# A change to a kernel

A Trainium2 kernel in raw Bass. Each change is traced through the code before it is run; then its result is given, and at the end why.

## The inputs

From the reference program:

~~~python
D_MODEL = 2048
BATCH = 1
SEQ = 256
DEPTH = 1
N_HEADS = 16
QK_NOPE_DIM = 128
QK_ROPE_DIM = 64
QK_HEAD_DIM = QK_NOPE_DIM + QK_ROPE_DIM
V_HEAD_DIM = 128
Q_LORA_RANK = 512
KV_LORA_RANK = 512
ROPE_THETA = 10000.0
Q_BLOCK = 128
POOL_WINDOWS = (2, 4, 8, 16)
POOL_GROUPS = 4
POOL_GROUP_DIM = D_MODEL // 8
POOL_WIDTH = POOL_GROUPS * POOL_GROUP_DIM
N_BRANCHES = 2
D_FF = (8 * D_MODEL + 3 * 256 - 1) // (3 * 256) * 256
EPS = 1e-6
IN_SPLITS = (Q_LORA_RANK, KV_LORA_RANK, QK_ROPE_DIM, POOL_WIDTH, N_BRANCHES * D_MODEL)
D_IN = sum(IN_SPLITS)
CHUNK = 64
SB_HEADS = 8
SB_HEAD_DIM = 128
SB_WIDTH = SB_HEADS * SB_HEAD_DIM
SGU_GROUPS = 8
SGU_GROUP_DIM = 128
SGU_WIDTH = SGU_GROUPS * SGU_GROUP_DIM
SGU_LEN = 128
D_FF_2 = 4 * D_MODEL
IN_COLS = 3 * SB_WIDTH + 2 * SGU_WIDTH + 2 * D_MODEL
_drawn_inputs = setup_inputs
def setup_inputs(seed=0):
    out = dict(first_inputs(seed))
    for name, value in second_inputs(seed + 1).items():
        if name != "x":
            out[name + "_2"] = value
    return out
def setup_inputs(seed=0):
    import zlib
    import numpy as np
    out = dict(_drawn_inputs(seed))
    spreads = {}
    factors = {'attn_norm_g': 4.413,
     'b_gate': 8.0,
     'q_a_norm_g': 8.0,
     'kv_a_norm_g': 8.0,
     'q_norm_g': 8.0,
     'k_norm_g': 8.0,
     'pool_scale': 14.532,
     'ffn_norm_g': 12.816,
     'g_q_2': 200.0,
     'g_k_2': 200.0,
     'sgu_ln_g_2': 38.384,
     'sgu_ln_b_2': 200.0,
     'b_spatial_2': 31.616,
     'g_mix_2': 5.24,
     'g_ff_2': 8.0}
    for name, (base, spread) in spreads.items():
        noise = np.random.default_rng([zlib.crc32(name.encode()), seed]).standard_normal(out[name].shape)
        drawn = base * np.exp(spread * noise) if base else spread * noise
        out[name] = __import__('jax').numpy.asarray(drawn.astype(out[name].dtype))
    for name, factor in factors.items():
        out[name] = (out[name] * factor).astype(out[name].dtype)
    return out
~~~

## The kernel

This version passes the check below. Parts that the changes do not touch are left out, as marked.

~~~python
import numpy as np
import concourse.bass as bass
from concourse import mybir
F32 = mybir.dt.float32
F32R = mybir.dt.float32r
I32 = mybir.dt.int32
ALU = mybir.AluOpType
ACT = mybir.ActivationFunctionType
AX = mybir.AxisListType
P = 128
TOK = 2
S = TOK * P
D = 2048
KC = D // P
N = 512
EPS = 1e-6
Q_RANK, KV_RANK, ROPE, POOL = 512, 512, 64, 1024
NOPE, VDIM, HEADS = 128, 128, 16
QK = NOPE + ROPE
HALF = ROPE // 2
POOL_WINDOWS = (2, 4, 8, 16)
D_FF = 5632
COL_KV = Q_RANK
COL_KR = COL_KV + KV_RANK
COL_POOL = COL_KR + ROPE
COL_GATE = COL_POOL + POOL
PAIRS = HEADS // 2
SM_SCALE = QK ** -0.5
SB = 1024
SB_HEADS = 8
SGU = 1024
GROUPS = 8
CHUNK = 64
D_FF2 = 8192
COL_U = 3 * SB
COL_VS = COL_U + SGU
COL_GATE2 = COL_VS + SGU
SB_SCALE = 128 ** -0.5
RAW = 4
SPLIT = 4
LEAD = 4
LO_CREDIT = 2 * RAW
EVAC_CREDIT = 2
NB1 = D_FF // N
NB2 = D_FF2 // N
T_QK, T_WS, T_US, T_FF2 = NB1, NB1 + 4, NB1 + 5, 7
C_ID, C_CAUSAL, C_AFTER, C_ONES, C_PAST, C_FREQ = 0, 128, 512, 640, 768, 896
C_END = 928
TWO_PI = 2 * np.pi
PI_1 = 6.28125
PI_2 = float(np.float32(np.round((TWO_PI - PI_1) * 2 ** 21) / 2 ** 21))
PI_3 = float(TWO_PI - PI_1 - PI_2)
MAGIC = 1.5 * 2 ** 23
PI_MAX = 3.1415925
FULL = (KC, N)
SHORT = (4, N)
SUB = [FULL, (4, 2 * QK), SHORT]
PLAN = [
    ("in", 1, [FULL, FULL, (KC, P), FULL, FULL]),
    ("pool", 2, [(8, N), (8, N)]),
    ("heads_first", 1, SUB),
    ("heads", (PAIRS - 2) // 2, SUB + SUB),
    ("heads_last", 1, SUB),
    ("attn_o", 1, [(KC - 4, N)] * 2 + [SHORT] * 2 + [FULL] * 2),
    ("out", 1, [FULL] * 4),
    ("ffn_first", 1, [FULL, FULL]),
    ("ffn", NB1 - 2, [FULL, FULL] + [SHORT] * 4),
    ("ffn_last", 1, [FULL, FULL] + [SHORT] * 8),
    ("in2", 1, [FULL] * 10),
    ("gates2", SB_HEADS // 2 - 1, [FULL] * 2),
# ... lines 71 to 77 left out
class At:
    def __init__(self, name, i=0):
        gran = panel = 0
        for stage, turns, panels in PLAN:
            sizes = [k // 2 for k, _ in panels]
            if stage == name:
                break
            gran += turns * sum(sizes)
            panel += turns * len(panels)
        self.i, self.panels = i, panels
        self.gran0, self.panel0 = gran, panel
        self.starts = [sum(sizes[:p]) for p in range(len(sizes) + 1)]
        self.per = self.starts[-1]
        assert turns == 1 or self.per % (2 * RAW) == 0
    def gran(self, p, k=0):
        return self.i * self.per + (self.gran0 + self.starts[p] + k)
    def slot(self, p, k=0):
        return (self.gran0 + self.starts[p] + k) % SPLIT
    def raw_slot(self, p, k=0):
        return (self.gran0 + self.starts[p] + k) // 2 % RAW
    def loads(self, p, k=0):
        return self.i * (16 * self.per // (2 * RAW)) + 16 * ((self.gran0 + self.starts[p] + k) // (2 * RAW) + 1)
    def end(self, p):
        return self.gran(p, self.panels[p][0] // 2)
    def panel(self, p):
        return self.i * len(self.panels) + (self.panel0 + p)
    def pair(self, p):
        return (self.panel0 + p) % 2
def two_blocks(nc, x, positions, attn_norm_g, w_in, b_gate, q_a_norm_g, w_q_b, kv_a_norm_g, w_kv_b,
# ... lines 107 to 111 left out
    def place(name, shape, dtype=F32, offset=None):
        size = 4 * int(np.prod(shape[1:]))
        if offset is None:
            offset = at_byte[0]
            at_byte[0] += (size + 31) // 32 * 32
        return nc.alloc_sbuf_tensor_at(name, shape, dtype, offset=offset)
    xres = place("xres", [P, TOK, D])
    lhs_hi = place("lhs_hi", [P, KC, S], F32R)
    lhs_lo = place("lhs_lo", [P, KC, S], F32R)
    raw = place("raw", [P, RAW, 4, N])
    w_hi = place("w_hi", [P, SPLIT, 2, N], F32R)
    w_lo = place("w_lo", [P, SPLIT, 2, N], F32R)
    mix = place("mix", [P, TOK, 2 * D])
    act_t = place("act_t", [P, KC, S])
    low_at = at_byte[0]
    low_hi = place("low_hi", [P, 8, S], F32R)
    low_lo = place("low_lo", [P, 8, S], F32R)
    qk_t = place("qk_t", [P, 16, S], offset=low_at)
    con = place("con", [P, C_END])
# ... lines 131 to 140 left out
    def part(start, *shape):
        size = int(np.prod(shape))
        ap = arena[:, start:start + size]
        if len(shape) == 2:
            return ap.rearrange("p (a b) -> p a b", a=shape[0])
        if len(shape) == 3:
            return ap.rearrange("p (a b c) -> p a b c", a=shape[0], b=shape[1])
        return ap
# ... lines 149 to 179 left out
    BLOCKS = [(r, f, kq) for r, f in ((1, 2), (2, 3), (4, 6), (5, 7)) for kq in range(3)]
# ... lines 181 to 194 left out
    ws_t = mix[:, 1, 1024:2048].rearrange("p (g i) -> p g i", g=GROUPS)
    w_grp = act_t[:, 8:16, :].rearrange("p (g c) d -> p g c d", g=4)
    gain_rows = act_t[0:KC, 0, 0:P]
    cq_rows = mix[:, :, D:D + N]
    ckv_rows = mix[:, :, D + N:D + 2 * N]
    u_rows = mix[:, :, D + 2 * N:2 * D]
    ident = con[:, C_ID:C_ID + P]
    causal = con[:, C_CAUSAL:C_CAUSAL + 384]
    after = con[:, C_AFTER:C_AFTER + P]
    ones = con[:, C_ONES:C_ONES + P]
    past = con[:, C_PAST:C_PAST + P]
    freq = con[:, C_FREQ:C_FREQ + HALF]
    ss, inv = small[:, 0:8], small[:, 8:16]
    x_inv = small[:, 72:74]
    x_ss = small[:, 74:82].rearrange("p (t b) -> p t b", t=TOK)
    inv_x = small[:, 82:90]
    kr_ss, cq_ss, cq_inv = small[:, 16:18], small[:, 18:20], small[:, 20:22]
    row_max, row_sum, row_inv = small[:, 24:28], small[:, 28:32], small[:, 32:36]
    pos_f = small[:, 36:38]
    ln_mv, ln_inv = small[:, 40:44], small[:, 44:46]
    ln_stats = small[:, 48:72]
    pairs = [nc.alloc_psum_tensor(f"pair{i}", [P, TOK, N], F32) for i in range(2)]
    aux = nc.alloc_psum_tensor("aux", [P, 4, N], F32)
    third = aux[:, 2:4, :]
    sem = nc.alloc_semaphore
    raw_loaded = [sem(f"raw_loaded{r}") for r in range(RAW)]
    hi_ready = sem("hi_ready")
    lo_ready = sem("lo_ready")
    gran_used = sem("gran_used")
    evac_done = sem("evac_done")
    ident_loaded = sem("ident_loaded")
    x_loaded = [sem(f"x_loaded{b}") for b in range(4)]
    x_inv_ready = sem("x_inv_ready")
    gain_turned = sem("gain_turned")
    gain_t_ready = sem("gain_t_ready")
    scaled = sem("scaled")
    loaded = {n: sem("loaded_" + n) for n in (
        "con", "pos", "cols", "cq", "pool", "qk", "bias", "gain", "qk2", "ln", "gain_rows")}
    side_go = sem("side_go")
    bias_used = sem("bias_used")
    sumsq = sem("sumsq")
    ms_ready = sem("ms_ready")
    rms_ready = sem("rms_ready")
    rows_ready = sem("rows_ready")
    turned = sem("turned")
    lhs_hi_ready = sem("lhs_hi_ready")
    lhs_ready = sem("lhs_ready")
    angles = sem("angles")
    sines = sem("sines")
# ... lines 244 to 269 left out
    hid_ready = sem("hid_ready")
    row_flipped = sem("row_flipped")
    row_moved = [sem(f"row_moved{i}") for i in range(2)]
    flipped = sem("flipped")
    moving = sem("moving")
    moved = sem("moved")
    hid_hi_ready = sem("hid_hi_ready")
    moved_taken = sem("moved_taken")
    qk2_sq = sem("qk2_sq")
    gelu_done = sem("gelu_done")
    ln_done = sem("ln_done")
    ws_ready = sem("ws_ready")
    sgu_mm = sem("sgu_mm")
    keys_copied = sem("keys_copied")
    values_copied = sem("values_copied")
    z_done = sem("z_done")
    z_split = sem("z_split")
    z_log = sem("z_log")
    keep_ready = sem("keep_ready")
    tail_done = sem("tail_done")
    log_a = sem("log_a")
    a_exp = sem("a_exp")
    a_ready = sem("a_ready")
    out_done = sem("out_done")
    def hid_rows(low, c0):
        return low[:, c0:c0 + 4, :].rearrange("p c (t a i) -> p (c t) a i", t=TOK, a=4)
    def token_rows(ap):
        return ap.rearrange("(t p) n -> p t n", p=P)
    block = nc.Block()
    with block:
        @block.sync
        def _(sp):
            def load(at, p, w, col, row0=0, groups=None):
                kch, n = at.panels[p]
                for g in range(kch // 4) if groups is None else groups:
                    k = 2 * g
                    sp.wait_ge(lo_ready, at.gran(p, k) + 2)
                    rows = w[bass.ds(row0 + g * 4 * P, 4 * P), bass.ds(col, n)]
                    sp.dma_start(raw[:, at.raw_slot(p, k), :, 0:n],
                                 rows.rearrange("(c p) n -> p c n", p=P)
                                 ).then_inc(raw_loaded[at.raw_slot(p, k)], 16)
            w1, w2 = w_in[0], w_in_2[0]
            at = At("in")
            sp.dma_start(ident, consts[:, C_ID:C_ID + P]).then_inc(ident_loaded, 16)
            for b in range(4):
                blk = slice(b * N, (b + 1) * N)
                sp.dma_start(xres[:, :, blk], token_rows(x[0])[:, :, blk]).then_inc(x_loaded[b], 16)
                if b == 0:
                    sp.dma_start(gain_rows, attn_norm_g[0].rearrange("(c p) -> c p", p=P)
                                 ).then_inc(loaded["gain_rows"], 16)
                load(at, 0, w1, COL_POOL, groups=[b])
            for p, col in enumerate((COL_POOL + N, COL_KR, 0, COL_KV)):
                load(at, p + 1, w1, col)
            with sp.Fori(0, 2) as i:
                for p in range(2):
                    load(At("pool", i), p, w_pool_o[0], i * (2 * N) + p * N)
            def sub(at, p, u):
                load(at, p, w1, u * N + COL_GATE)
                load(at, p + 1, w_q_b[0], u * (2 * QK))
                load(at, p + 2, w_kv_b[0], (u * P) * 4)
            sub(At("heads_first"), 0, 0)
            with sp.Fori(0, (PAIRS - 2) // 2) as i:
                for s in range(2):
                    sub(At("heads", i), 3 * s, i * 2 + (1 + s))
# ... lines 334 to 346 left out
            def ffn_block(at, i):
                load(at, 0, w_ffn_gate[0], i * N + N)
                load(at, 1, w_ffn_up[0], i * N + N)
                for j in range(4):
                    load(at, 2 + j, w_ffn_down[0], j * N, i * N)
            with sp.Fori(0, NB1 - 2) as i:
                ffn_block(At("ffn", i), i)
            ffn_block(At("ffn_last"), NB1 - 2)
# ... lines 355 to 357 left out
            for p in range(10):
                load(At("in2"), p, w2, starts[p // 2] + p % 2 * N)
            with sp.Fori(0, 2) as i:
                for p in range(2):
                    load(At("gates2", i), p, w2, i * (2 * N) + (COL_GATE2 + D + p * N))
            for p in range(2):
                load(At("gates2", 2), p, w2, COL_GATE2 + p * N)
            for p in range(2):
                load(At("gates2_last"), p, w2, COL_GATE2 + (2 + p) * N)
            with sp.Fori(0, 4) as i:
                load(At("mix2", i), 0, w_ob_2[0], i * N)
                load(At("mix2", i), 1, w_oa_2[0], i * N)
            for p in range(4):
                load(At("out2"), p, w_out_2[0], p * N)
            load(At("ffn2_first"), 0, w_ff1_2[0], 0)
            def ffn2_block(at, i):
                load(at, 0, w_ff1_2[0], i * N + N)
                for j in range(4):
                    load(at, 1 + j, w_ff2_2[0], j * N, i * N)
            with sp.Fori(0, NB2 - 2) as i:
                ffn2_block(At("ffn2", i), i)
            ffn2_block(At("ffn2_last"), NB2 - 2)
            for j in range(4):
                load(At("ffn2_last"), 5 + j, w_ff2_2[0], j * N, (NB2 - 1) * N)
            last = At("ffn2_last")
            for j in range(4):
                sp.wait_ge(evac_done, last.panel(5 + j) + 1 + EVAC_CREDIT)
                sp.dma_start(token_rows(out[0])[:, :, j * N:(j + 1) * N],
                             xres[:, :, j * N:(j + 1) * N]).then_inc(out_done, 16)
            sp.wait_ge(out_done, 4 * 16)
        @block.gpsimd
        def _(pool):
            def to_all(dst, row, what):
                pool.dma_start(dst, row.partition_broadcast(P)).then_inc(loaded[what], 16)
            pool.wait_ge(x_loaded[3], 16)
            pool.dma_start(con[:, P:C_END], consts[:, P:C_END]).then_inc(loaded["con"], 16)
            with nc.allow_non_contiguous_dma("a few columns"):
                pool.dma_start(pos_i[:], positions[0].rearrange("(t p) -> p t", p=P)).then_inc(loaded["pos"], 16)
                pool.dma_start(cols[:, 0:8], pool_scale[0].rearrange("g (c p) -> p (g c)", p=P)
                               ).then_inc(loaded["cols"], 16)
                pool.dma_start(cols[:, 8:16], b_spatial_2[0].rearrange("g p -> p g")).then_inc(loaded["cols"], 16)
            to_all(gain_k, k_norm_g[0], "qk")
            to_all(gain_q, q_norm_g[0], "qk")
            to_all(gain_cq, q_a_norm_g[0], "cq")
            to_all(gain_ckv, kv_a_norm_g[0], "cq")
            pool.dma_start(pool_a, pool_mats).then_inc(loaded["pool"], 16)
            pool.dma_start(w_grp, w_pool_grp[0].rearrange("g (c p) d -> p g c d", p=P)
                           ).then_inc(loaded["pool"], 16)
            pool.wait_ge(low_turned, 4)
            nc.gpsimd.memset(mix[:, :, D:2 * D], 1.0).then_inc(mix_ones, 1)
            to_all(bias, b_gate[0, 0:N], "bias")
            with pool.Fori(1, PAIRS) as u:
                pool.wait_ge(bias_used, u)
                to_all(bias, b_gate[0, bass.ds(u * N, N)], "bias")
            def move(b, first=False, src=turn_in, dst=turn_out):
                pool.wait_ge(flipped, b + 1)
                if not first:
                    pool.wait_ge(moved_taken, b)
                pool.sem_inc(moving, 1)
                for f in range(4):
                    for a in range(4):
                        pool.dma_start(dst[f * 32:(f + 1) * 32, a], src[a * 32:(a + 1) * 32, f]
                                       ).then_inc(moved, 16)
            def move_rows(n):
                pool.wait_ge(row_flipped, n + 1)
                if n >= 2:
                    r, f, kq = BLOCKS[n - 2]
                    pool.wait_ge(lhs_ready, 8 * f + 2 * kq + 2)
                for f in range(4):
                    for a in range(4):
                        pool.dma_start(turn_t[n % 2][f * 32:(f + 1) * 32, a],
                                       turn_x[n % 2][a * 32:(a + 1) * 32, f]).then_inc(row_moved[n % 2], 16)
# ... lines 430 to 455 left out
        def _(act):
            def hi(at, p, k0, k1, after_panel=None):
                for k in range(k0, k1):
                    width = at.panels[p][1] if after_panel is None else after_panel
                    act.wait_ge(raw_loaded[at.raw_slot(p, k)], at.loads(p, k))
                    act.wait_ge(gran_used, at.gran(p, k) + 1)
                    h = (at.gran0 + at.starts[p] + k) % 2
                    nc.scalar.activation(w_hi[:, at.slot(p, k), :, 0:width],
                                         raw[:, at.raw_slot(p, k), 2 * h:2 * h + 2, 0:width],
                                         ACT.Copy).then_inc(hi_ready, 1)
            def panel_done(at, p):
                act.wait_ge(gran_used, at.end(p) + SPLIT)
            def root(n_before, dst, src):
                act.wait_ge(ms_ready, n_before + 1)
                nc.scalar.activation(dst, src, ACT.Sqrt).then_inc(rms_ready, 1)
            def squares_of(b, at=None, p=None):
                if at is not None:
                    act.wait_ge(evac_done, at.panel(p) + 1 + EVAC_CREDIT)
                for t in range(TOK):
                    nc.scalar.activation(mix[:, 1, 2 * D - N:2 * D], xres[:, t, b * N:(b + 1) * N],
                                         ACT.Square, accum_out=x_ss[:, t, b:b + 1])
                    act.drain()
                if b == 3:
                    act.sem_inc(sumsq, 1)
            def x_norm(n_roots):
                root(n_roots, x_inv, x_inv)
            def piece(r, p, free=None):
                act.wait_ge(turned, {1: 3, 2: 5, 3: 13, 4: 15, 5: 17}[r] + p)
                if free is not None:
                    act.wait_ge(gran_used, free)
                kq, t = p // 2, p % 2
                nc.scalar.activation(lhs_hi[:, 4 * kq:4 * kq + 4, t * P:(t + 1) * P],
                                     aux[:, p % 4, :].rearrange("p (c t) -> p c t", c=4),
                                     ACT.Copy).then_inc(lhs_hi_ready, 1)
            def pieces(r, kq, free=None):
                piece(r, 2 * kq, free)
                piece(r, 2 * kq + 1, free)
            def scaled_pieces(kq):
                for p in (2 * kq, 2 * kq + 1):
                    t = p % 2
                    act.wait_ge(scaled, p + 1)
                    nc.scalar.activation(lhs_hi[:, 4 * kq:4 * kq + 4, t * P:(t + 1) * P],
                                         mix[:, t, kq * N:(kq + 1) * N].rearrange("p (c t) -> p c t", c=4),
                                         ACT.Copy).then_inc(lhs_hi_ready, 1)
            def moved_block(n, kq, free):
                act.wait_ge(row_moved[n % 2], 256 * (n // 2) + 256)
                act.wait_ge(gran_used, free)
                nc.scalar.activation(hid_rows(lhs_hi, 4 * kq), turn_t[n % 2].rearrange("p a n i -> p n a i"),
                                     ACT.Copy).then_inc(lhs_hi_ready, 2)
            def refill(kq):
                nc.scalar.activation(lhs_hi[:, 4 * kq:4 * kq + 4, :], act_t[:, 4 * kq:4 * kq + 4, :],
                                     ACT.Copy).then_inc(lhs_hi_ready, 1)
            def bridge(r, at, p, nxt, between=None):
                n = BLOCKS.index((r, {1: 2, 2: 3, 4: 6, 5: 7}[r], 0))
                for kq in range(2):
                    hi(at, p, 4 + 2 * kq, 6 + 2 * kq)
                    moved_block(n + kq, kq, at.gran(p, 2 * kq + 2) + SPLIT)
                hi(at, p, 8, 12)
                moved_block(n + 2, 2, at.gran(p, 6) + SPLIT)
                if between is not None:
                    between()
                hi(nxt, 0, 4, 6)
                pieces(r, 3, at.gran(p, 8) + SPLIT)
                hi(nxt, 0, 6, 8)
# ... lines 520 to 537 left out
            def low_squares(p):
                panel_done(at, p)
                for t in range(TOK):
                    nc.scalar.activation(junk, pairs[at.pair(p)][:, t, :], ACT.Square,
                                         scale=x_inv[:, t:t + 1], accum_out=cq_ss[:, t:t + 1])
                    act.drain()
                act.sem_inc(sumsq, 1)
# ... lines 545 to 579 left out
            def turned_low():
                for q in range(4):
                    act.wait_ge(low_turned, q + 1)
                    c0, t = 4 * (q // 2), q % 2
                    nc.scalar.activation(low_hi[:, c0:c0 + 4, t * P:(t + 1) * P],
                                         aux[:, q, :].rearrange("p (c t) -> p c t", c=4),
                                         ACT.Copy).then_inc(low_hi_ready, 1)
            def attend_a(u):
                root(u + 2, inv, inv)
            def attend_b(u):
                act.wait_ge(qk_turned, u)
                nc.scalar.activation(q_tn, aux[:, 0, :].rearrange("p (h t) -> p h t", h=2), ACT.Copy)
                nc.scalar.activation(k_tn, aux[:, 1, :].rearrange("p (h t) -> p h t", h=2), ACT.Copy)
                nc.scalar.activation(q_rope, aux[:, 2, 0:S], ACT.Copy)
                for h in range(2):
                    own = slice(h * ROPE, (h + 1) * ROPE)
                    nc.scalar.activation(k_rope[own, h, :], aux[own, 3, 0:S], ACT.Copy)
                act.drain().then_inc(qk_copied, 1)
            def attend_c(u):
                act.wait_ge(max_ready, u)
                for h in range(2):
                    for t in range(TOK):
                        c = slice(0, P) if t == 0 else slice(P, 3 * P)
                        nc.scalar.activation(probs[:, h, c], probs[:, h, c], ACT.Exp,
                                             bias=row_max[:, 2 * t + h:2 * t + h + 1],
                                             accum_out=row_sum[:, 2 * t + h:2 * t + h + 1])
                act.drain().then_inc(exp_done, 1)
            def attend_d(u):
                act.wait_ge(p_turned, u)
                nc.scalar.activation(p_t, aux[:, 2:4, 0:384], ACT.Copy).then_inc(p_copied, 1)
            def attend_e(u):
                act.wait_ge(av_done, u)
                nc.scalar.activation(act_t[:, bass.ds(u * 2 - 2, 2), :],
                                     aux[:, 0, :].rearrange("p (h t) -> p h t", h=2), ACT.Copy
                                     ).then_inc(av_stored, 1)
            def rows_q(at, p, u):
                panel_done(at, p)
                nc.scalar.activation(squares, pairs[at.pair(p)][:, :, 0:2 * QK].rearrange(
                    "p t (h d) -> p t h d", h=2), ACT.Square).then_inc(q_sq, 1)
            def rows_kv(at, p, u):
                panel_done(at, p)
                kv = pairs[at.pair(p)][:].rearrange("p t (h d) -> p t h d", h=2)
                act.wait_ge(q_sq, u * 2 + 2)
                nc.scalar.activation(squares[:, :, :, 0:NOPE], kv[:, :, :, 0:NOPE], ACT.Square)
                nc.scalar.activation(v_rows, kv[:, :, :, NOPE:NOPE + VDIM], ACT.Copy)
                act.drain().then_inc(kv_sq, 1)
# ... lines 626 to 683 left out
            squares_of(3, at, 3)
            def hid_turn(b, c0=0, first=0):
                act.wait_ge(moved, (b + first) * 256 + 256)
                nc.scalar.activation(hid_rows(low_hi, c0), turn_out.rearrange("p a n i -> p n a i"),
                                     ACT.Copy).then_inc(hid_hi_ready, 1)
            def gate_function(at, p, b, func, src):
                panel_done(at, p)
                act.wait_ge(hid_ready, b + 1)
                for t in range(TOK):
                    nc.scalar.activation(act_f[:, t, :], src[:, t, :], func, scale=x_inv[:, t:t + 1])
                act.drain().then_inc(act_ready, 1)
# ... lines 695 to 702 left out
            def block(at, i, last=False):
                hi(at, 0, 4, 8)
                hid_turn(i)
                hi(at, 1, 0, 4)
                gate_function(at, 0, i + 1, ACT.Sigmoid, pairs[at.pair(0)][:])
                hi(at, 1, 4, 8)
                for j in range(4):
                    hi(at, 2 + j, 0, 2)
                hi(at, 5, 2, 4)
                if last:
                    hid_turn(NB1 - 1, 4)
                hi(at, 5, 4, 6)
# ... lines 715 to 732 left out
            def values2(at, p):
                panel_done(at, p)
                for t in range(TOK):
                    nc.scalar.activation(vb[:, t, (p - 8) * N:(p - 7) * N], pairs[at.pair(p)][:, t, :],
                                         ACT.Copy, scale=x_inv[:, t:t + 1])
                act.drain().then_inc(gelu_done, 1)
            def next_key(head):
                nc.scalar.activation(k_head, qk_t[:, bass.ds(head + 8, 1), :].rearrange("p a t -> p (a t)"),
                                     ACT.Copy)
                act.drain().then_inc(keys_copied, 1)
            def qk_moved(b):
                act.wait_ge(moved, 256 * (T_QK + b + 1))
                nc.scalar.activation(hid_rows(qk_t, 4 * b), turn_out.rearrange("p a n i -> p n a i"),
                                     ACT.Copy).then_inc(moved_taken, 1)
# ... lines 747 to 784 left out
                    def gated_half(b):
                        act.wait_ge(moved, 256 * (T_US + b + 1))
                        nc.scalar.activation(hid_rows(act_t, 4 * b), us_t.rearrange("p a n i -> p n a i"),
                                             ACT.Copy).then_inc(moved_taken, 1)
# ... lines 789 to 795 left out
            def head2(at, p, head, last=False):
# ... lines 797 to 810 left out
                if last:
                    for kq in range(3):
                        act.wait_ge(gran_used, at.gran(p, 2 * kq + 2) + SPLIT)
                        refill(kq)
                        if kq:
# ... lines 816 to 850 left out
            def block2(at, i, last=False):
                hi(at, 0, 4, 8)
                hi(at, 1, 0, 2)
                hid_turn(i + NB1, 0, T_FF2)
                hi(at, 1, 2, 4)
                gate_function(at, 0, i + (NB1 + 1), ACT.Relu, third)
                hi(at, 1, 4, 8)
                hi(at, 4, 2, 4)
                if last:
                    hid_turn(NB1 + NB2 - 1, 4, T_FF2)
                hi(at, 4, 4, 6)
# ... lines 862 to 867 left out
        def _(dve):
            v = nc.vector
            def lo(at, p, k0, k1, width=None):
                for k in range(k0, k1):
                    n = at.panels[p][1] if width is None else width
                    h = (at.gran0 + at.starts[p] + k) % 2
                    dve.wait_ge(hi_ready, at.gran(p, k) + 1)
                    v.tensor_tensor(w_lo[:, at.slot(p, k), :, 0:n],
                                    raw[:, at.raw_slot(p, k), 2 * h:2 * h + 2, 0:n],
                                    w_hi[:, at.slot(p, k), :, 0:n].bitcast(F32),
                                    ALU.subtract).then_inc(lo_ready, 1)
            def panel_done(at, p):
                dve.wait_ge(gran_used, at.end(p) + SPLIT)
            def inverse_root(n_roots, dst, src, count, between=None):
                v.tensor_scalar(dst, src, 1.0 / count, EPS, ALU.mult, ALU.add).then_inc(ms_ready, 1)
                if between is not None:
                    between()
                dve.wait_ge(rms_ready, n_roots + 1)
                v.reciprocal(dst, dst)
                dve.drain()
            def x_norm(n_sums, n_roots):
                dve.wait_ge(sumsq, n_sums + 1)
                v.tensor_reduce(ss[:, 0:2], x_ss, AX.X, ALU.add)
                dve.drain()
                inverse_root(n_roots, x_inv, ss[:, 0:2], D)
                dve.sem_inc(x_inv_ready, 1)
            def gained(b):
                c = slice(b * N, (b + 1) * N)
                v.tensor_tensor(mix[:, :, c], xres[:, :, c],
                                gain[:, c].unsqueeze(1).broadcast_to([P, TOK, N]), ALU.mult
                                ).then_inc(rows_ready, 2)
            def pieces(n_hi, kq):
                for p in (2 * kq, 2 * kq + 1):
                    dst = slice(p % 2 * P, (p % 2 + 1) * P)
                    dve.wait_ge(lhs_hi_ready, n_hi + p + 1)
                    v.tensor_tensor(lhs_lo[:, 4 * kq:4 * kq + 4, dst],
                                    aux[:, p % 4, :].rearrange("p (c t) -> p c t", c=4),
                                    lhs_hi[:, 4 * kq:4 * kq + 4, dst].bitcast(F32),
                                    ALU.subtract).then_inc(lhs_ready, 1)
            def refill(n_hi, kq):
                dve.wait_ge(lhs_hi_ready, n_hi + kq + 1)
                c = slice(4 * kq, 4 * kq + 4)
                v.tensor_tensor(lhs_lo[:, c, :], act_t[:, c, :], lhs_hi[:, c, :].bitcast(F32),
                                ALU.subtract).then_inc(lhs_ready, 2)
            def flip_rows(n):
                if n >= 2:
                    dve.wait_ge(row_moved[n % 2], 256 * (n // 2))
                kq = BLOCKS[n][2]
                v.transpose(turn_x[n % 2].rearrange("p f n i -> p n f i"),
                            mix[:, :, kq * N:(kq + 1) * N].rearrange("p t (c d) -> p c t d", c=4)
                            ).then_inc(row_flipped, 1)
            def moved_block(n_hi, n, kq):
                dve.wait_ge(lhs_hi_ready, n_hi + 2 * kq + 2)
                v.tensor_tensor(hid_rows(lhs_lo, 4 * kq), turn_t[n % 2].rearrange("p a n i -> p n a i"),
                                hid_rows(lhs_hi, 4 * kq).bitcast(F32), ALU.subtract).then_inc(lhs_ready, 2)
# ... lines 923 to 936 left out
                def table(t):
                    return t if heads is None else t.unsqueeze(2).broadcast_to([P, TOK, heads, ROPE])
                def halves(ap):
                    if heads is None:
                        return ap[:, :, 0:HALF], ap[:, :, HALF:ROPE]
                    return ap[:, :, :, 0:HALF], ap[:, :, :, HALF:ROPE]
# ... lines 943 to 975 left out
            def rope_tables():
                dve.wait_ge(sines, 1)
                v.tensor_copy(cosd[:, :, HALF:ROPE], cosd[:, :, 0:HALF])
                v.tensor_scalar(sind[:, :, 0:HALF], sind[:, :, HALF:ROPE], -1.0, None, ALU.mult)
# ... lines 980 to 1006 left out
            def low_norm(p, n_sums, n_roots, gains, rows):
                dve.wait_ge(sumsq, n_sums + 1)
                inverse_root(n_roots, cq_inv, cq_ss, Q_RANK)
                v.tensor_tensor(cq_inv, cq_inv, x_inv, ALU.mult)
                dve.drain()
                for t in range(TOK):
                    ins = v.scalar_tensor_tensor(rows[:, t, :], pairs[at.pair(p)][:, t, :],
                                                 cq_inv[:, t:t + 1], gains, ALU.mult, ALU.mult)
                dve.drain().then_inc(evac_done, 1)
# ... lines 1016 to 1060 left out
            def turned_low():
                for q in range(4):
                    dve.wait_ge(low_hi_ready, 8 + q + 1)
                    c0, t = 4 * (q // 2), q % 2
                    v.tensor_tensor(low_lo[:, c0:c0 + 4, t * P:(t + 1) * P],
                                    aux[:, q, :].rearrange("p (c t) -> p c t", c=4),
                                    low_hi[:, c0:c0 + 4, t * P:(t + 1) * P].bitcast(F32),
                                    ALU.subtract).then_inc(low_ready, 1)
            def per_head(scales, first, n):
                return scales[:, first:first + 4].rearrange("p (t h) -> p t h", t=TOK).unsqueeze(3).broadcast_to(
                    [P, TOK, 2, n])
# ... lines 1072 to 1083 left out
            def attend_b(u):
                rope(q_rope_rows, q_rows[:, :, :, NOPE:QK], rope_a, rope_b, 2)
                dve.sem_inc(qk_done, 1)
# ... lines 1087 to 1155 left out
            def add_branch(pair, col):
                a = mix[:, :, bass.ds(col + D, N)]
                m = mix[:, :, bass.ds(col, N)]
                v.tensor_tensor(a, a, pairs[pair][:], ALU.mult)
                dve.drain().then_inc(evac_done, 1)
                v.tensor_tensor(m, m, a, ALU.add)
                dve.drain().then_inc(rows_ready, 2)
            def add_x(at, p, col, pair=None):
                panel_done(at, p)
                xs = xres[:, :, col:col + N]
                ps = pairs[at.pair(p) if pair is None else pair][:]
                v.tensor_tensor(xs, xs, ps, ALU.add)
                dve.drain().then_inc(evac_done, 1)
# ... lines 1169 to 1190 left out
            def last_branch():
                panel_done(at, 5)
                add_branch(at.pair(5), 3 * N)
# ... lines 1194 to 1207 left out
                def last_block():
                    add_x(at, 3, 3 * N)
                    gained(3)
                bridge(n_hi, n, at, 3, nxt, last_block)
            out_panels(At("out"), At("ffn_first"), 20, 3, 1)
            def hid_turn(b, c0=0):
                dve.wait_ge(hid_hi_ready, b + 1)
                v.tensor_tensor(hid_rows(low_lo, c0), turn_out.rearrange("p a n i -> p n a i"),
                                hid_rows(low_hi, c0).bitcast(F32), ALU.subtract).then_inc(moved_taken, 1)
            def flip(b, src, dst=turn_in):
                if b is not None:
                    dve.wait_ge(moved, b * 256)
                v.transpose(dst.rearrange("p f n i -> p n f i"), src).then_inc(flipped, 1)
            def by_chunk(rows):
                return rows.rearrange("p t (c d) -> p c t d", c=4)
            def silu_gate(at, p, b):
                dve.wait_ge(act_ready, b + 1)
                for t in range(TOK):
                    v.scalar_tensor_tensor(hid[:, t, :], pairs[at.pair(p)][:, t, :], x_inv[:, t:t + 1],
                                           act_f[:, t, :], ALU.mult, ALU.mult)
                dve.drain().then_inc(evac_done, 1)
            def times_up(at, p, b):
                panel_done(at, p)
                for t in range(TOK):
                    v.scalar_tensor_tensor(hid[:, t, :], pairs[at.pair(p)][:, t, :], x_inv[:, t:t + 1],
                                           hid[:, t, :], ALU.mult, ALU.mult)
                dve.drain().then_inc(evac_done, 1)
                dve.sem_inc(hid_ready, 1)
                flip(b, by_chunk(hid))
# ... lines 1237 to 1299 left out
            def panel_taken(n):
                dve.wait_ge(gelu_done, n)
                dve.sem_inc(evac_done, 1)
# ... lines 1303 to 1351 left out
            def head2(at, p, head, last=False):
# ... lines 1353 to 1357 left out
                dve.wait_ge(z_log, head + 1)
                v.tensor_tensor(z_pos, z_pos, z_abs, ALU.add)
                v.tensor_tensor(z_neg, z_neg, z_abs, ALU.subtract)
                dve.drain()
# ... lines 1362 to 1387 left out
            def mix_turn(at, i):
                m = mix[:, :, bass.ds(i * N, N)]
                panel_done(at, 0)
                v.tensor_tensor(m, m, pairs[at.pair(0)][:], ALU.mult)
                dve.drain().then_inc(evac_done, 1)
# ... lines 1393 to 1409 left out
            def last_mix():
                panel_done(at, 1)
                add_branch(at.pair(1), 3 * N)
# ... lines 1413 to 1415 left out
            def relu_square(at, b, src):
                dve.wait_ge(act_ready, b + 1)
                for t in range(TOK):
                    v.scalar_tensor_tensor(hid[:, t, :], src[:, t, :], x_inv[:, t:t + 1], act_f[:, t, :],
                                           ALU.mult, ALU.mult)
                dve.drain().then_inc(evac_done, 1)
                dve.sem_inc(hid_ready, 1)
                flip(b + T_FF2, by_chunk(hid))
            x_norm(5, 18)
            lo(at, 0, 8, 12)
            relu_square(at, NB1, pairs[at.pair(0)][:])
            def block2(at, i, last=False):
                lo(at, 0, 4, 8)
                lo(at, 1, 0, 2)
                hid_turn(i + NB1)
                lo(at, 1, 2, 4)
                relu_square(at, i + (NB1 + 1), third)
                for j in range(4):
                    lo(at, 1 + j, 4, 6)
                    if last and j == 2:
                        hid_turn(NB1 + NB2 - 1, 4)
                    add_x(at, 1 + j, j * N, j % 2)
            with dve.Fori(0, NB2 - 2) as i:
                block2(At("ffn2", i), i)
            at = At("ffn2_last")
            block2(at, NB2 - 2, True)
            for j in range(4):
                if j < 2:
                    lo(at, 5 + j, 4, 6)
                add_x(at, 5 + j, j * N, j % 2)
        @block.tensor
        def _(pe):
            def granule(at, p, k, left, c0, ps, start=True, stop=True):
                kch, n = at.panels[p]
                hi_t, lo_t = left
                pe.wait_ge(lo_ready, at.gran(p, k) + 1 + LO_CREDIT)
                s = at.slot(p, k)
                for c in range(2):
                    ch = 2 * k + c
                    for t in range(TOK):
                        tok = slice(t * P, (t + 1) * P)
                        x_hi, x_lo = hi_t[:, c0 + ch, tok], lo_t[:, c0 + ch, tok]
                        nc.tensor.matmul(ps[:, t, 0:n], x_hi, w_hi[:, s, c, 0:n],
                                         start=start and ch == 0, stop=False)
                        nc.tensor.matmul(ps[:, t, 0:n], x_hi, w_lo[:, s, c, 0:n], start=False, stop=False)
                        mm = nc.tensor.matmul(ps[:, t, 0:n], x_lo, w_hi[:, s, c, 0:n], start=False,
                                              stop=stop and ch == kch - 1)
                mm.then_inc(gran_used, 1)
            def bank_free(at, p):
                pe.wait_ge(evac_done, at.panel(p) - 1 + EVAC_CREDIT)
            def gemm(at, p, left, c0=0, groups=None, ps=None, start=True, stop=True):
                ps = pairs[at.pair(p)] if ps is None else ps
                kch = at.panels[p][0]
                groups = range(kch // 4) if groups is None else groups
                if groups[0] == 0:
                    bank_free(at, p)
                for g in groups:
                    granule(at, p, 2 * g, left, c0, ps, start, stop)
                    granule(at, p, 2 * g + 1, left, c0, ps, start, stop)
            wide, low = (lhs_hi, lhs_lo), (low_hi, low_lo)
            def turn(dst, src):
                return nc.tensor.transpose(dst, src, ident[0:src.shape[0], :])
            def pieces(r, f, kq):
                pe.wait_ge(rows_ready, 8 * r + 2 * kq + 2)
                for p in (2 * kq, 2 * kq + 1):
                    if p >= 4:
                        pe.wait_ge(lhs_ready, 8 * f + p - 3)
                    for c in range(4):
                        ins = turn(aux[:, p % 4, c * P:(c + 1) * P],
                                   mix[:, p % 2, (4 * kq + c) * P:(4 * kq + c + 1) * P])
                    ins.then_inc(turned, 1)
            def gemm_after(at, f, left, c0=0, r=None, ps=None):
                for g in range(4):
                    pe.wait_ge(lhs_ready, 8 * f + 2 * g + 2)
                    gemm(at, 0, left, c0, [g], ps)
                    if g == 1:
                        pieces(r, f, 3)
            def x_pieces(kq):
                pe.wait_ge(x_loaded[kq], 16)
                for p in (2 * kq, 2 * kq + 1):
                    if p == 3:
                        pe.wait_ge(gain_t_ready, 1)
                    if p >= 4:
                        pe.wait_ge(scaled, p - 3)
                    for c in range(4):
                        ins = turn(aux[:, p % 4, c * P:(c + 1) * P],
                                   xres[:, p % 2, (4 * kq + c) * P:(4 * kq + c + 1) * P])
                    ins.then_inc(turned, 1)
            pe.wait_ge(ident_loaded, 16)
            pe.wait_ge(loaded["gain_rows"], 16)
            nc.tensor.transpose(aux[:, 3, 0:KC], gain_rows, ident[0:KC, 0:KC]).then_inc(gain_turned, 1)
            at = At("in")
            x_pieces(0)
# ... lines 1509 to 1513 left out
            gemm(at, 1, wide)
            bank_free(at, 2)
            dst = pairs[at.pair(2)][:, 0, 0:S]
            for k in range(KC // 2):
                pe.wait_ge(lo_ready, at.gran(2, k) + 1 + LO_CREDIT)
                s = at.slot(2, k)
                for c in range(2):
                    ch = 2 * k + c
                    nc.tensor.matmul(dst, w_hi[:, s, c, 0:P], lhs_hi[:, ch, :], start=ch == 0, stop=False)
                    nc.tensor.matmul(dst, w_lo[:, s, c, 0:P], lhs_hi[:, ch, :], start=False, stop=False)
                    mm = nc.tensor.matmul(dst, w_hi[:, s, c, 0:P], lhs_lo[:, ch, :], start=False,
                                          stop=ch == KC - 1)
                mm.then_inc(gran_used, 1)
            gemm(at, 3, wide, groups=[0, 1])
            pe.wait_ge(kr_copied, 1)
# ... lines 1529 to 1535 left out
            for c in range(8):
# ... lines 1537 to 1541 left out
                if c % 2:
                    mm.then_inc(pool_mm, 1)
            gemm(at, 4, wide)
            pe.wait_ge(pool_out, 1)
            for j in range(8):
# ... lines 1547 to 1551 left out
                if j % 2:
                    mm.then_inc(pool_mm, 1)
            with pe.Fori(0, 2) as i:
                for p in range(2):
# ... lines 1556 to 1558 left out
            def turn_low():
                pe.wait_ge(low_rows, 1)
                for q in range(4):
                    rows = cq_rows if q < 2 else ckv_rows
                    for c in range(4):
                        ins = turn(aux[:, q, c * P:(c + 1) * P], rows[:, q % 2, c * P:(c + 1) * P])
                    ins.then_inc(low_turned, 1)
            def turn_qk(u):
                pe.wait_ge(qk_done, u)
                for t in range(TOK):
                    for h in range(2):
                        c = slice(h * S + t * P, h * S + (t + 1) * P)
                        turn(aux[:, 0, c], q_rows[:, t, h, 0:NOPE])
                        turn(aux[:, 1, c], k_rows[:, t, h, 0:NOPE])
                    c = slice(t * P, (t + 1) * P)
                    turn(aux[:, 2, c], q_rope_rows[:, t].rearrange("p h d -> p (h d)"))
                    ins = turn(aux[:, 3, c], k_rope_rows[:, t].rearrange("p h d -> p (h d)"))
                ins.then_inc(qk_turned, 1)
            def score(u):
                pe.wait_ge(qk_copied, u)
                parts = [(h, t, slice(t * P, (2 * t + 1) * P)) for h in range(2) for t in range(TOK)]
                for h, t, c in parts:
                    nc.tensor.matmul(aux[:, h, c], q_tn[:, h, t * P:(t + 1) * P], k_tn[:, h, 0:(t + 1) * P],
                                     start=t == 0, stop=False)
                for h, t, c in parts:
                    mm = nc.tensor.matmul(aux[:, h, c], q_rope[:, t * P:(t + 1) * P],
                                          k_rope[:, h, 0:(t + 1) * P], start=False, stop=t == 1)
                mm.then_inc(scored, 1)
            def turn_p(u):
                pe.wait_ge(p_ready, u)
                for h in range(2):
                    for b in range(3):
                        ins = turn(aux[:, 2 + h, b * P:(b + 1) * P], probs[:, h, b * P:(b + 1) * P])
                ins.then_inc(p_turned, 1)
            def values(u):
                pe.wait_ge(p_copied, u)
                for h in range(2):
                    dst = aux[:, 0, h * S:(h + 1) * S]
                    nc.tensor.matmul(dst, v_rows[:, 0, h, :], p_t[:, h, 0:S], start=True, stop=False)
                    mm = nc.tensor.matmul(dst[:, P:S], v_rows[:, 1, h, :], p_t[:, h, S:S + P],
                                          start=False, stop=True)
                mm.then_inc(av_done, 1)
            def sub(at, p, u, has_last):
                gemm(at, p, wide, groups=[0, 1])
# ... lines 1603 to 1651 left out
            def block(at, i, last=False):
                gemm(at, 0, wide)
                gemm(at, 1, wide)
                pe.wait_ge(moved_taken, i + 1)
                for j in range(4):
                    gemm(at, 2 + j, low)
# ... lines 1658 to 1668 left out
            def spatial():
                pe.wait_ge(ln_done, 1)
                for g in range(GROUPS):
                    mm = nc.tensor.matmul(aux[:, g // 2, (g % 2) * S:(g % 2 + 1) * S].rearrange("p (t d) -> p t d", t=TOK),
                                          ws_t[:, g, :], vs[:, :, g * P:(g + 1) * P], start=True, stop=True)
                    if g % 2:
                        mm.then_inc(sgu_mm, 1)
            for p in range(1, 10):
                gemm(at, p, wide, groups=[0])
# ... lines 1678 to 1680 left out
            def head2(at, p, head):
                pe.wait_ge(keys_copied, head + 1)
                q_head = qk_t[:, bass.ds(head, 1), :].rearrange("p a t -> p (a t)")
                nc.tensor.matmul(aux[:, 0, 0:S], k_head[:, 0:P], q_head, start=True, stop=True)
                nc.tensor.matmul(aux[:, 0, S:S + P], k_head[:, P:S],
                                 qk_t[:, bass.ds(head, 1), P:S].rearrange("p a t -> p (a t)"),
                                 start=True, stop=True).then_inc(z_done, 1)
                gemm(at, p, wide, groups=[0, 1])
                pe.wait_ge(keep_ready, head + 1)
                nc.tensor.matmul(aux[:, 1, 0:384], after, z_pos, start=True, stop=False)
                nc.tensor.matmul(aux[:, 1, P:S], ones, z_pos[:, S:S + P], start=False, stop=True
                                 ).then_inc(tail_done, 1)
                gemm(at, p, wide, groups=[2, 3])
                pe.wait_ge(a_ready, head + 1)
                pe.wait_ge(values_copied, head + 1)
                nc.tensor.matmul(aux[:, 2, 0:S], v_head[:, 0, :], att[:, 0:S], start=True, stop=False)
                nc.tensor.matmul(aux[:, 2, P:S], v_head[:, 1, :], att[:, S:S + P], start=False, stop=True
                                 ).then_inc(av_done, 1)
            with pe.Fori(0, SB_HEADS // 2 - 1) as i:
# ... lines 1700 to 1708 left out
                pe.wait_ge(lhs_ready, 8 * 5 + 2 * g + 6)
                gemm(at, 1, wide, 8, [g])
            with pe.Fori(1, 3) as i:
                gemm(At("mix2", i), 0, wide)
                gemm(At("mix2", i), 1, wide, 8)
            at = At("mix2", 3)
            for kq in range(4):
                gemm(at, kq // 2, wide, kq // 2 * 8, [kq % 2])
            at = At("out2")
            gemm_after(at, 6, wide, 0, 4)
            for p in range(1, 4):
                gemm(at, p, wide)
            at = At("ffn2_first")
            gemm_after(at, 7, wide, 0, 5)
            def block2(at, i, last=False):
                gemm(at, 0, wide, ps=third)
                pe.wait_ge(moved_taken, i + (NB1 + T_FF2 + 1))
                for j in range(4):
                    gemm(at, 1 + j, low, ps=pairs[j % 2])
            with pe.Fori(0, NB2 - 2) as i:
                block2(At("ffn2", i), i)
            at = At("ffn2_last")
            block2(at, NB2 - 2, True)
            pe.wait_ge(moved_taken, NB1 + NB2 + T_FF2)
            for j in range(4):
                gemm(at, 5 + j, low, 4, ps=pairs[j % 2])
_INS = ["x", "positions", "attn_norm_g", "w_in", "b_gate", "q_a_norm_g", "w_q_b", "kv_a_norm_g",
        "w_kv_b", "q_norm_g", "k_norm_g", "w_attn_o", "w_pool_grp", "pool_scale", "w_pool_o", "w_out",
        "ffn_norm_g", "w_ffn_gate", "w_ffn_up", "w_ffn_down", "g_mix_2", "w_in_2", "g_q_2", "g_k_2",
        "sgu_ln_g_2", "sgu_ln_b_2", "w_spatial_2", "b_spatial_2", "w_oa_2", "w_ob_2", "w_out_2",
        "g_ff_2", "w_ff1_2", "w_ff2_2"]
def shape_constants():
    r = np.arange(P)
    con = np.zeros((P, C_END), np.float32)
    con[:, C_ID:C_ID + P] = np.eye(P)
    for b in (0, 2):
        con[:, C_CAUSAL + b * P:C_CAUSAL + (b + 1) * P] = np.where(r[None, :] <= r[:, None], 0.0, -3e38)
    con[:, C_AFTER:C_AFTER + P] = r[:, None] > r[None, :]
    con[:, C_ONES:C_ONES + P] = 1.0
    con[:, C_PAST:C_PAST + P] = r[:, None] < r[None, :]
    half = np.arange(HALF, dtype=np.float32)
    con[:, C_FREQ:C_FREQ + HALF] = (np.float32(10000.0) ** (-half / np.float32(HALF)))[None, :]
    mats = np.zeros((P, 4, 384), np.float32)
    src = np.arange(S)[:, None]
    dst = np.arange(S)[None, :]
    for g, w in enumerate(POOL_WINDOWS):
        lo = np.maximum(dst + 1 - w, 0)
        a = np.where((src >= lo) & (src <= dst), 1.0 / (dst + 1 - lo), 0.0) - (src == dst)
        mats[:, g, 0:S] = a[0:P, :]
        mats[:, g, S:S + P] = a[P:S, P:S]
    return con, mats
def kernel(**inputs):
# ... lines 1761 to 1766 left out
    for name, a in named:
        arrays[f"in_{name}"] = a
        args.append(nc.dram_tensor(f"in_{name}", a.shape, mybir.dt.from_np(a.dtype), kind="ExternalInput").ap())
    args.append(nc.dram_tensor("out_x", (1, S, D), F32, kind="ExternalOutput").ap())
# ... lines 1771 to 1774 left out
~~~

## The check

Each version is built for the chip and then run in the instruction-level simulator with its race detector on. The run must end, and the outputs must be finite and agree with the reference within bounds. A version can fail by a data race, a semaphore race, a deadlock, NaN or inf, wrong values, a read of memory that it has not written, or a refusal by the build. The simulator fills memory that was never written with NaN and refuses most reads of bytes that still belong to an earlier tile. The race detector takes semaphore waits and drains, with what follows from them, as order. Queue order serves between TensorE's matmuls and transposes, except in the row-tile case below; on another engine it does not order a compute instruction's write after an earlier compute instruction's read, whatever the distance. It also counts as data races, when nothing orders them, two engines on one PSUM bank and 32-partition quadrant, reads included; two matmuls from different row tiles of one tiling mode into one bank and quadrant; and two Pool instructions in which different Q7 cores both read or both write the same 16 partitions, the cores being counted from each operand's start partition. A wait on an engine's compute instruction covers its earlier compute instructions. Most reads of SBUF or PSUM bytes last written under another tensor's name are refused, padding included.

## Change 1, to the kernel above

~~~diff
--- before.py
+++ after.py
@@ -43,6 +43,7 @@
 EVAC_CREDIT = 2
 NB1 = D_FF // N
 NB2 = D_FF2 // N
+TAIL = [(0, 3 * N, 4 * N), (1, 3 * N, 3 * N + 256), (1, 3 * N + 256, 4 * N)]
 T_QK, T_WS, T_US, T_FF2 = NB1, NB1 + 4, NB1 + 5, 7
 C_ID, C_CAUSAL, C_AFTER, C_ONES, C_PAST, C_FREQ = 0, 128, 512, 640, 768, 896
 C_END = 928
@@ -291,6 +292,8 @@
     a_exp = sem("a_exp")
     a_ready = sem("a_ready")
     out_done = sem("out_done")
+    tail_mm = sem("tail_mm")
+    tail_rows = sem("tail_rows")
     def hid_rows(low, c0):
         return low[:, c0:c0 + 4, :].rearrange("p c (t a i) -> p (c t) a i", t=TOK, a=4)
     def token_rows(ap):
@@ -380,11 +383,14 @@
             for j in range(4):
                 load(At("ffn2_last"), 5 + j, w_ff2_2[0], j * N, (NB2 - 1) * N)
             last = At("ffn2_last")
-            for j in range(4):
+            for j in range(3):
                 sp.wait_ge(evac_done, last.panel(5 + j) + 1 + EVAC_CREDIT)
                 sp.dma_start(token_rows(out[0])[:, :, j * N:(j + 1) * N],
                              xres[:, :, j * N:(j + 1) * N]).then_inc(out_done, 16)
-            sp.wait_ge(out_done, 4 * 16)
+            for n, (t, c0, c1) in enumerate(TAIL):
+                sp.wait_ge(tail_rows, n + 1)
+                sp.dma_start(out[0, t * P:(t + 1) * P, c0:c1], xres[:, t, c0:c1]).then_inc(out_done, 16)
+            sp.wait_ge(out_done, (3 + len(TAIL)) * 16)
         @block.gpsimd
         def _(pool):
             def to_all(dst, row, what):
@@ -1439,10 +1445,14 @@
                 block2(At("ffn2", i), i)
             at = At("ffn2_last")
             block2(at, NB2 - 2, True)
-            for j in range(4):
+            for j in range(3):
                 if j < 2:
                     lo(at, 5 + j, 4, 6)
                 add_x(at, 5 + j, j * N, j % 2)
+            for n, (t, c0, c1) in enumerate(TAIL):
+                dve.wait_ge(tail_mm, n + 1)
+                v.tensor_tensor(xres[:, t, c0:c1], xres[:, t, c0:c1], pairs[1][:, t, c0 - 3 * N:c1 - 3 * N], ALU.add)
+                dve.drain().then_inc(tail_rows, 1)
         @block.tensor
         def _(pe):
             def granule(at, p, k, left, c0, ps, start=True, stop=True):
@@ -1730,8 +1740,20 @@
             at = At("ffn2_last")
             block2(at, NB2 - 2, True)
             pe.wait_ge(moved_taken, NB1 + NB2 + T_FF2)
-            for j in range(4):
+            for j in range(3):
                 gemm(at, 5 + j, low, 4, ps=pairs[j % 2])
+            bank_free(at, 8)
+            pe.wait_ge(lo_ready, at.gran(8, 1) + 1 + LO_CREDIT)
+            for t, c0, c1 in TAIL:
+                tok, cs = slice(t * P, (t + 1) * P), slice(c0 - 3 * N, c1 - 3 * N)
+                for ch in range(4):
+                    s, c = at.slot(8, ch // 2), ch % 2
+                    ps = pairs[1][:, t, cs]
+                    first = ch == 0
+                    nc.tensor.matmul(ps, low_hi[:, 4 + ch, tok], w_hi[:, s, c, cs], start=first, stop=False)
+                    nc.tensor.matmul(ps, low_hi[:, 4 + ch, tok], w_lo[:, s, c, cs], start=False, stop=False)
+                    mm = nc.tensor.matmul(ps, low_lo[:, 4 + ch, tok], w_hi[:, s, c, cs], start=False, stop=ch == 3)
+                mm.then_inc(tail_mm, 1)
 _INS = ["x", "positions", "attn_norm_g", "w_in", "b_gate", "q_a_norm_g", "w_q_b", "kv_a_norm_g",
         "w_kv_b", "q_norm_g", "k_norm_g", "w_attn_o", "w_pool_grp", "pool_scale", "w_pool_o", "w_out",
         "ffn_norm_g", "w_ffn_gate", "w_ffn_up", "w_ffn_down", "g_mix_2", "w_in_2", "g_q_2", "g_k_2",
~~~

### Trace

1. The hunks, in order.
   - `TAIL` names three pieces: (0, 1536, 2048), (1, 1536, 1792), (1, 1792, 2048), each as token half and columns.
   - Two new semaphores, `tail_mm` and `tail_rows`.
   - SP: the output loop shrinks to `range(3)`. Three stores wait on `tail_rows`, and the final wait on `out_done` becomes (3+3)*16 = 96.
   - DVE: the last loop shrinks to `range(3)`. Three adds follow, reading `pairs[1][:, t, ...]` and writing `xres`.
   - PE: the last gemm loop shrinks to `range(3)`. Panel 8 is then computed by hand into `pairs[1]`, piece by piece, incrementing `tail_mm`.

2. `TAIL` against shapes. `c0 - 3*N : c1 - 3*N` gives 0:512 for t=0, then 0:256 and 256:512 for t=1. `pairs[1]` is [128, 2, 512] F32, so each t is 512*4 = 2048 bytes, one PSUM bank. Piece 0 lies in the t=0 bank. Pieces 1 and 2 both lie in the t=1 bank, on all 128 partitions. Together the three cover the old panel exactly once.

3. SP counts. The first three stores wait on `evac_done` for panels 5, 6 and 7, which `add_x` for j = 0, 1, 2 still increments. `tail_rows` reaches 1, 2, 3 from the drains, and SP waits for 1, 2, 3. There are six stores at 16 each, so `out_done` reaches 96. Sharing one semaphore among stores in flight is harmless here, because only the full total is waited for. Rows `t*P:(t+1)*P` of `out[0]` match the `(t p)` layout of `token_rows`. The stores close.

4. DVE: is the lo work for panel 8 lost with the shorter loop? `lo(at, 5 + j, 4, 6)` runs only for j = 0 and 1. A SHORT panel has two granules, so granules 4 and 5 counted from panel 5 are panel 7's, and counted from panel 6 they are panel 8's. Both calls stay under `range(3)`. The matching ACT `hi` lines are left out in part and unchanged.
   Each `hi` waits for `gran_used` at its own granule + 1. With four slots, panel 8's granules reuse those of panel 6, whose gemm still increments `gran_used`.

5. Removed increments. The old panel 8 gave two `gran_used` and one `evac_done`. Their printed takers were `add_x` for j = 3 (`panel_done(at, 8)`) and SP's fourth store, both removed. No printed wait needs the missing counts. Whether an omitted ACT line does cannot be seen, and panel 8 is the last panel of the program, so no later granule needs its slots.

6. PE entry: is `pairs[1]` free? `bank_free(at, 8)` waits for `evac_done` at `panel(8) - 1 + 2`. Panel 6's evacuation gives `panel(6) + 1 + 2`, which equals `panel(8) - 2 + 1 + 2`, the same number. Panel 6 is j = 1 and used `pairs[1]`, so its read is finished before the first new matmul. Panel 7 uses `pairs[0]`, other banks.

7. PE operands. `lo_ready` at `gran(8, 1) + 1 + LO_CREDIT` covers both granules of panel 8, and lo follows hi, so `w_hi` and `w_lo` in the two slots are written. For ch = 0..3, `at.slot(8, ch // 2)` and `ch % 2` give (k=0; c=0,1) and (k=1; c=0,1). `low_hi[:, 4 + ch, tok]` matches the old call with c0 = 4, and the wait on `moved_taken` above the loop stays. The widths are 512, 256 and 256, each within one bank.

8. Accumulation: does piece 2's `start=first` harm piece 1? By the Trainium skill's page on PSUM, a first matmul clears the written-bits of the whole bank in the quadrants it writes, but not the data. Piece 1 has taken all its twelve matmuls by then, and PE runs in order, so its sums stay. The values are right if they are read undisturbed.

9. Piece 0 evacuation. `tail_mm` = 1 comes from its twelfth matmul. DVE then reads `pairs[1][:, 0, 0:512]` while PE writes the t=1 bank for piece 1. These are different banks, so there is no conflict. The `xres` columns were last written by DVE's own `add_x` in `block2` with j = 3, followed by `dve.drain()`.

10. Piece 1 evacuation: can it meet PE in one bank? PE's loop is: twelve matmuls, `mm.then_inc(tail_mm, 1)`, next piece.
   - After `tail_mm` = 2, PE goes straight on to piece 2, writing `pairs[1][:, 1, 256:512]`.
   - DVE, released by `dve.wait_ge(tail_mm, 2)`, reads `pairs[1][:, 1, 0:256]`.
   - The columns are disjoint, but the bank is the same 2 KiB and all four quadrants are shared.
   - The only waits in the new PE code are `bank_free(at, 8)` and the `lo_ready` wait, both before the loop. PE never waits on `tail_rows`.
   - DVE waits only for piece 1's count, not for `tail_mm` = 3.

   So piece 2's twelve matmuls and DVE's second add have no order between them in either direction. The same PSUM page says that a TensorE write and a VectorE read in one bank and quadrant collide even at disjoint columns, and that hardware does not arbitrate. The check counts this as a data race. The suspicion stands.

11. Does timing or an indirect chain save it? DVE's second add follows its first add and drain, but that orders only DVE. A late DVE could start after piece 2 had finished, yet no semaphore says so, and the detector goes by order. The third add waits for `tail_mm` = 3, after all PE writes, so it is clean.

12. Weighing. The counts of `out_done`, `tail_rows`, `tail_mm`, `evac_done` and `lo_ready` close, so no hang is expected. The values and operand shapes are sound. The one fault is splitting the t=1 bank by columns: DVE's read of piece 1 is unordered with PE's writes of piece 2 in the same bank and quadrants, on every schedule. The forecast is a data race of the PSUM bank kind.

Verdict before the run: it fails with a data race (chance of passing: 4 in 100).

### Result

The version failed with a data race.

~~~text
PsumBankConflict: PSUM bank conflict (core 0): DVE READ(pair1) and the earlier PE WRITE(pair1) both use PSUM bank 3, partitions 0-31, and nothing orders them: the earlier instruction is PE instruction #11735 and engine DVE is only synchronized with PE instructions through #11723.
Prior Instruction I-12416 :  PE Matmult out=[dt.float32@pair1_set+768:[[1024, 128], [1, 256]]] in=[dt.float32r@w_hi_53_set+3840:[[4096, 128], [1, 256]], dt.float32r@low_lo_58_set+1920:[[2048, 128], [1, 128]]] start_tensor_calc=False stop_tensor_calc=True tile_size=(128, 128) tile_position=(0, 0)  update:S[tail_mm]++1
Current Instruction I-5784 : DVE TensorTensor wait:S[tail_mm]>=2 out=[dt.float32@xres_49_set+3584:[[4096, 128], [1, 256]]] in=[dt.float32@xres_49_set+3584:[[4096, 128], [1, 256]], dt.float32@pair1_set+512:[[1024, 128], [1, 256]]] op=AluOpType.add 
~~~

## Trying a fix

Step 10 found this. PE's #11735, piece 2's last matmul at `pair1` element 768, follows #11723, piece 1's last, by twelve matmuls, while DVE reads element 512 after `tail_mm>=2`. Bank 3 holds both. Piece 2 needs its own bank; `third` is already evacuated.

~~~diff
--- before.py
+++ after.py
@@ -1452,5 +1452,6 @@
             for n, (t, c0, c1) in enumerate(TAIL):
                 dve.wait_ge(tail_mm, n + 1)
-                v.tensor_tensor(xres[:, t, c0:c1], xres[:, t, c0:c1], pairs[1][:, t, c0 - 3 * N:c1 - 3 * N], ALU.add)
+                src = third if c0 > 3 * N else pairs[1]
+                v.tensor_tensor(xres[:, t, c0:c1], xres[:, t, c0:c1], src[:, t, c0 - 3 * N:c1 - 3 * N], ALU.add)
                 dve.drain().then_inc(tail_rows, 1)
         @block.tensor
@@ -1749,5 +1750,5 @@
                 for ch in range(4):
                     s, c = at.slot(8, ch // 2), ch % 2
-                    ps = pairs[1][:, t, cs]
+                    ps = (third if c0 > 3 * N else pairs[1])[:, t, cs]
                     first = ch == 0
                     nc.tensor.matmul(ps, low_hi[:, 4 + ch, tok], w_hi[:, s, c, cs], start=first, stop=False)
~~~

Only piece 2 has `c0 > 3 * N`, so it alone moves, to `aux[:, 3, 256:512]`; piece 1 can be read meanwhile. The last use of `third` ends in `relu_square`, after ACT's `act_ready`, and `bank_free(at, 8)` waits for a later `evac_done` count. Both sides choose the bank by the same test, and all counts stay. The remaining risk is a use of `aux` or a dependence on panel 8's removed `gran_used` increments in left-out lines, which looks small. Chance of passing: 94 in 100.

The patched version passed the check.

The run confirms that moving piece 2's matmuls and its add to `third` removes the conflict in the simulator; the patched version was not run on a chip. The patch cures the fault: it adds no wait, and piece 1's add may still overlap piece 2's matmuls. It gives up none of the three pieces or stores, and costs only the use of one bank of `aux` that is free by then. No other printed place needs mending.

## Why change 1 failed

The rule is that of the check and of the Trainium skill's page on PSUM: TensorE and VectorE are kept apart by bank and 32-partition quadrant, and disjoint columns do not separate them.

Before the change, `add_x` began with `panel_done(at, p)`, so the whole panel was finished before its read.

A chip could be harmed: the PSUM page reports error 1004 and wrong data for a TensorE write overlapping a VectorE read.

The trace in hindsight. The trace's forecast was right, and step 10 decided it. The credit sum of step 6 recounts: panel(8) + 1 on both sides. Steps 4 and 5 rest partly on left-out ACT lines and say so. The patched version, which keeps the fourth `add_x`, the fourth store and the fourth gemm turn removed, shows by passing that no omitted wait needed those counts. It also supports steps 3 and 7 on the store counts and operands.

To carry over. When one PSUM bank's output is split into column pieces so that VectorE can read one while TensorE computes the next, check that the pieces lie in different banks or in different 32-partition quadrants, or that a wait orders the read against the next piece's matmuls, on either side.
